# A change to a kernel

A Trainium2 kernel in raw Bass. Each change is traced through the code before it is run; then its result is given, and at the end why.

## The inputs

From the reference program:

~~~python
D_MODEL = 1024
BATCH = 1
SEQ = 128
DEPTH = 4
DEC_BATCH = 1
DEC_SEQ = 256
PAST_LEN = 128
GRID_W = 64
N_MIXERS = 3
N_ATTN_LAYERS = (DEPTH + 2) // 3
N_POOL_LAYERS = (DEPTH + 1) // 3
N_RET_LAYERS = DEPTH // 3
HEAD_DIM = 128
N_HEADS = D_MODEL // HEAD_DIM
N_KV_HEADS = 2
Q_BLOCK = 128
ROPE_THETA = 10000.0
POOL_WINDOWS = (2, 4, 8, 16)
POOL_GROUP = D_MODEL // 4
RET_HEADS = 8
RET_DK = D_MODEL // RET_HEADS
RET_DV = 2 * RET_DK
RET_CHUNK = 128
N_GROUPS = 4
EXPERTS_PER_GROUP = 4
N_EXPERTS = N_GROUPS * EXPERTS_PER_GROUP
D_EXPERT = 256
TOP_K_IN_GROUP = 2
EPS = 1e-6
kernel_name = 'hybrid_diffusion_trunk_step'
~~~

The reference program's inputs, by name, type and shape:

~~~text
x_prompt: float32 [1, 128, 1024]
x_sample: float32 [1, 256, 1024]
cache_k: float32 [1, 2, 128, 2, 128]
cache_v: float32 [1, 2, 128, 2, 128]
state_ret: float32 [1, 1, 2, 8, 128, 256]
c: float32 [1, 1024]
c_ctx: float32 [1024]
norm1: float32 [4, 1024]
norm2: float32 [4, 1024]
w_ada: float32 [4, 1024, 6144]
b_ada: float32 [4, 6144]
attn_w_qkv: float32 [2, 1024, 1536]
attn_q_norm: float32 [2, 128]
attn_k_norm: float32 [2, 128]
attn_w_o: float32 [2, 1024, 1024]
pool_w: float32 [1, 4, 256, 256]
pool_scale: float32 [1, 1024]
ret_w_in: float32 [1, 1024, 6144]
ret_decay_logit: float32 [1, 2, 8]
ret_norm: float32 [1, 2048]
ret_w_out: float32 [1, 2048, 1024]
moe_w_router_g: float32 [4, 1024, 4]
moe_b_router_g: float32 [4, 4]
moe_w_router_e: float32 [4, 1024, 16]
moe_b_router_e: float32 [4, 16]
moe_w_gate: float32 [4, 16, 1024, 256]
moe_w_up: float32 [4, 16, 1024, 256]
moe_w_down: float32 [4, 16, 256, 1024]
norm_f: float32 [1024]
~~~

## The kernel

This version passes the check below. Parts that the changes do not touch are left out, as marked.

~~~python
from contextlib import ExitStack
import numpy as np
D = 1024
KD = D // 128
SEQ, DEC, PAST = 128, 256, 128
TILES = (SEQ + DEC) // 128
T = TILES * 128
COND = (0, 1, 1)
DEPTH = 4
HEADS, KV, HD = 8, 2, 128
NQKV = (HEADS + 2 * KV) * HD
NQK = HEADS + KV
RH, RK, RV = 8, 128, 256
GROUPS, PER = 4, 4
EXPERTS = GROUPS * PER
FE = 256
CAP = 64
SLOTS = 2 * CAP
# ... lines 19 to 24 left out
EPS = 1e-6
# ... lines 26 to 31 left out
def shape_constants():
    p = np.arange(128, dtype=np.float32)
    ident = np.eye(128, dtype=np.float32)
# ... lines 35 to 50 left out
    scale = np.float32(RK ** -0.5)
# ... lines 52 to 59 left out
    rope = np.stack([np.stack([cos, cos], 2), np.stack([-sin, sin], 2)], 1).reshape(2, 128, 2 * 128)
    rope = np.ascontiguousarray(rope.transpose(1, 0, 2))
# ... lines 62 to 67 left out
def build_trunk(nc, A, O, depth=DEPTH):
    import concourse.bass as bass
    from concourse import mybir
    F, R, I32 = mybir.dt.float32, mybir.dt.float32r, mybir.dt.int32
    ALU, ACT, AX = mybir.AluOpType, mybir.ActivationFunctionType, mybir.AxisListType
    ds = bass.ds
    PE, V, S, G = nc.tensor, nc.vector, nc.scalar, nc.gpsimd
    size = lambda shape: 4 * int(np.prod(shape))
# ... lines 76 to 81 left out
    def keep(name, shape, dt=F):
        return place(name, shape, dt)[0]
# ... lines 84 to 90 left out
    gate_bc = keep("gate_bc", [2, D])
    tmp_at = top[0]
    tmp = keep("residual_term", [2, 512])
    mraw = keep("ada_raw", [DEPTH, 48, 2])
    mods = keep("mods", [48, 2])
    kb = keep("const_base", [3 * 128 + 2 + 4 + QUADS - 1 + 64 + STEPS + EXPERTS * EXPERTS + UNITS + 2 * EXPERTS])
    vecs = keep("vector_rows", [3, 128])
    vT = keep("vectors", [96 + 192])
    cond32 = keep("cond_columns", [KD, 32])
    wr = keep("router_weights", [DEPTH, KD, 32])
# ... lines 101 to 107 stand in the diff
    unit_ids = keep("unit_experts", [DEPTH, UNITS], I32)
# ... lines 109 to 115 stand in the diff
    def region(*items, start=base):
        out, at = [], start
        for name, shape, *dt in items:
            t, at = place(name, shape, *(dt or [F]), at=at)
# ... lines 120 to 129 stand in the diff
    (oT, qT), _ = region(("oT", [HEADS, T]), ("qT", [HEADS, T]))
    (hp, win_a, win_b, icnt), _ = region(("h_padded", [KD, PW]), ("win_a", [2, PW]), ("win_b", [2, PW]),
                                         ("inv_count", [4, PW]), start=mix0)
    (uT,), dn_end = region(("pool_u", [KD, PW]), start=dn2_at)
    assert dn_end <= dn2_at + 2 * size([2, D])
    (yTo, rMT), dn_end = region(("yT_odd", [RH, T]), ("ret_mask", [RH, 128]), start=dn2_at)
# ... lines 136 to 147 stand in the diff
    assert dn_end <= dn_at + 2 * size([2, D])
    (yTe,), _ = region(("yT_even", [RH, T]))
    (hlo,), _ = region(("h_lo", [TILES, D], R))
# ... lines 151 to 158 stand in the diff
                                   start=mod_at)
    assert hg_end <= mod_at + size([4, D])
    (ofin,), _ = region(("y_final", [TILES, D]), start=mix0)
    y_rows = nc.dram_tensor("y_by_slot", (EXPERTS * CAP + UNITS * SUB, D), F, kind="Internal").ap()
    ident, tri, iota = kb[:, 0:128], kb[:, 128:256], kb[:, 256:384]
# ... lines 164 to 167 left out
    hpow, quad, at = kb[:, at:at + 32], kb[:, at + 32:at + 64], at + 64
# ... lines 169 to 173 left out
    ps = [nc.alloc_psum_tensor(f"bank{i}", [128, 512], F) for i in range(8)]
    sems = {}
    def sem(name):
        if name not in sems:
            sems[name] = nc.alloc_semaphore(name)
        return sems[name]
# ... lines 180 to 228 left out
    def atleast(eng, name, n):
        eng.wait_ge(sem(name), n + CREDIT.get(name, 0))
# ... lines 231 to 282 left out
        for half in range(2):
# ... lines 284 to 291 left out
    def _(sp):
# ... lines 293 to 326 left out
        for l in range(depth):
# ... lines 328 to 338 left out
            if l % 3 == 2:
# ... lines 340 to 353 left out
                sp.wait_ge(sem("ret_y"), RH)
# ... lines 355 to 415 left out
            sp.dma_start(dst, ofin[:, t, :]).then_inc(sem("stored"), 16)
        sp.wait_ge(sem("stored"), 16 * TILES)
# ... lines 418 to 429 stand in the diff
            last = PE.matmul(ps[bank][:, q * 128:(q + 1) * 128],
# ... lines 431 to 445 stand in the diff
        for kk in range(2):
# ... lines 447 to 482 left out
    def pe_attention(pe, l):
        f, a = first_panel["mix", l], l // 3
        def turn(heads, banks):
            for h in heads:
                b = ps[banks[h % len(banks)]]
                done = NQK * a + h
                if h - heads[0] >= len(banks):
                    pe.wait_ge(sem("qkT_sb"), done + 1 - len(banks))
                for t in range(TILES):
                    last = PE.transpose(b[:, t * 128:(t + 1) * 128], qkv[:, t, h * HD:(h + 1) * HD], ident)
                if h >= HEADS:
                    last = PE.transpose(b[:, 384:512], ckv[:, 0, (h - HEADS) * HD:(h - HEADS + 1) * HD], ident)
                last.then_inc(sem("qkT_ps"), 1)
# ... lines 496 to 499 left out
        pe.wait_ge(sem("hT_dve"), KD // 2 * (2 * l + 1))
        pe.wait_ge(sem("hT_act"), KD // 2 * (2 * l + 1))
        for i in range(3):
            panel_landed(pe, f + i)
            if i == 1 and l:
                pe.wait_ge(sem("gate_bc"), 4 * (2 * l + 1))
            if i == 2:
                pe.wait_ge(sem("qkv_sb"), 9 * a + 3)
            for t in range(TILES):
                pe_project(pe, f + i, t, KD, lambda k, t: hT[:, k, t * 128:(t + 1) * 128], (0, 4, 0)[i] + t)
                if l or i or t:
                    ada_turn(FIRST_ADA + 3 * i + t)
# ... lines 512 to 521 stand in the diff
        turn(range(0, HEADS), (4, 5, 6))
        if l == 0:
# ... lines 524 to 532 stand in the diff
        pe.wait_ge(sem("qk_ready"), 3 * TILES * (a + 1))
        turn(range(HEADS, NQK), (0, 1))
        pe.wait_ge(sem("qkT_sb"), NQK * (a + 1))
        def scores(h):
# ... lines 537 to 539 left out
            PE.matmul(ps[b0][:, 0:128], qT[:, h, 0:128], kT[:, g, 0:128], start=True, stop=True)
            PE.matmul(ps[b0][:, 128:512], qT[:, h, 128:256], kT[:, g, 128:512], start=True, stop=True)
# ... lines 542 to 589 left out
            pe_static_columns(pe, STATIC_ADA - 1)
# ... lines 591 to 598 stand in the diff
            for t in range(TILES):
# ... lines 600 to 606 left out
    def pe_retention(pe, l):
        f = first_panel["mix", l]
# ... lines 609 to 616 stand in the diff
                pe.wait_ge(sem(f"ada_landed{2 + j}"), 48 * (STATIC_ADA // 2) + 48 * h)
# ... lines 618 to 646 left out
        def mix(h):
# ... lines 648 to 674 left out
            PE.matmul(ps[5][:, 0:256], rqb[:, 1, :], rs0[:, 1, :], start=False, stop=True).then_inc(sem("ret_O_ps"), 1)
# ... lines 676 to 697 left out
        for half in range(2):
# ... lines 699 to 709 left out
    def pe_route(pe, l):
        n = 2 * l + 1
        pe.wait_ge(sem("hT_dve"), KD // 2 * (n + 1))
        pe.wait_ge(sem("hT_act"), KD // 2 * (n + 1))
        pe.wait_ge(sem("router_pad"), 1)
        pe.wait_ge(sem("router_landed"), 64 * DEPTH)
        for kk in range(2):
            for g in range(4):
# ... lines 718 to 728 stand in the diff
            PE.matmul(ps[2][:, t * 16:(t + 1) * 16], tri, asg[:, t, :], start=True, stop=t == 0)
            for u in range(t):
                PE.matmul(ps[2][:, t * 16:(t + 1) * 16], ones[:], asg[:, u, :], start=False, stop=u == t - 1)
# ... lines 732 to 738 stand in the diff
                last = PE.matmul(ps[half][:], Pm[:, j, t, :], part[:, t, half * 512:half * 512 + 512],
                                 start=t == 0 and n == 0, stop=t == TILES - 1 and n == 1)
        last.then_inc(sem(signal), 1)
    def pe_gathered_T(pe, signal):
        for k in range(KD):
            last = PE.transpose(ps[k // 4][:, (k % 4) * 128:(k % 4) * 128 + 128],
                                hgt[:].rearrange("p (c k) -> p k c", k=KD)[:, k, :], ident)
# ... lines 746 to 801 left out
        for half in range(2):
# ... lines 803 to 821 left out
        for half in range(2):
# ... lines 823 to 833 left out
    def _(pe):
        pe.wait_ge(sem("vec_landed"), 32)
        pe.wait_ge(sem("const_landed"), 16)
        for a in range(3):
            last = PE.transpose(ps[0][:, a * 96:(a + 1) * 96], vecs[0:96, a, :], ident[0:96, 0:96])
# ... lines 839 to 844 left out
        for l in range(depth):
# ... lines 846 to 859 stand in the diff
                pe_row(pe, l, q)
# ... lines 861 to 864 left out
        pe.wait_ge(sem("rstd"), TILES * (2 * depth + 1))
        for half in range(2):
# ... lines 867 to 878 left out
    def _(dve):
        step = Order(dve, "dve_step")
# ... lines 881 to 898 left out
        def ada_mod(l, idx, p, bank=4):
            atleast(dve, "ada_col", idx + 1)
# ... lines 901 to 916 stand in the diff
                    last = V.tensor_scalar(hT_out(l, sub, k, c), src, mod_col(1 + 3 * sub, k, c),
                                           mod_col(3 * sub, k, c), ALU.mult, ALU.add)
                last.then_inc(sem("hT_dve"), 1)
        def residual(l, order):
            b = prj_base[l] + (3 * TILES if l % 3 == 0 else 0)
            dve.wait_ge(sem("gate_bc"), 4 * (2 * l + 1))
            for m in range(2 * TILES):
# ... lines 924 to 929 left out
                V.tensor_tensor(tmp[:, m % 2, :], ps[3 * half + t][:], gate_bc[:, COND[t], half * 512:half * 512 + 512],
                                ALU.mult).then_inc(sem("mix_term"), 1)
        def attention(l):
# ... lines 933 to 937 left out
            for i, (h0, h1) in enumerate(((0, 4), (4, 8), (8, NQK))):
# ... lines 939 to 949 left out
                for t in range(TILES):
# ... lines 951 to 966 left out
                    V.tensor_tensor(qkv[:, t, o], qkv[:, t, o], ropet[:, o], ALU.add).then_inc(sem("qk_ready"), 1)
# ... lines 968 to 971 left out
            def maxima(h):
# ... lines 973 to 978 left out
                V.tensor_scalar(mx[:, 2 + h % 2, :], mx[:, h % 2, :], -float(HD) ** -0.5, None, ALU.mult).then_inc(sem("neg_max"), 1)
# ... lines 980 to 995 left out
        def pool(l):
            dve.wait_ge(sem("pool_pads"), 1)
            dve.wait_ge(sem("hT_dve"), KD // 2 * (2 * l + 1))
            dve.wait_ge(sem("hT_act"), KD // 2 * (2 * l + 1))
            dve.wait_ge(sem("count_landed"), 16)
            for g, win in enumerate(WINDOWS):
# ... lines 1002 to 1012 left out
                V.tensor_tensor(uT[:, 2 * g:2 * g + 2, PAD:PW - PAD], dst[:, :, PAD:PW - PAD],
                                hp[:, 2 * g:2 * g + 2, PAD:PW - PAD], ALU.subtract).then_inc(sem("pool_u"), 1)
                dve.wait_ge(sem("pool_u"), g + 1)
        def decay_tables():
# ... lines 1017 to 1033 left out
            for h in range(RH):
# ... lines 1035 to 1037 left out
                V.tensor_tensor(rMT[:, h, :], rMT[:, h, :], rof[:, h % 2, 0:128], ALU.add).then_inc(sem("mask_done"), 1)
        def retention(l):
            decay_tables()
            dve.wait_ge(sem("mask_exp"), 2 * RH + 1)
            dve.wait_ge(sem("mask_done"), RH)
            with dve.Fori(0, RH) as h:
                step.enter(h, 5)
                dve.wait_ge(sem("ret_qkv"), h + 1)
                V.tensor_copy(rqkv[:, 1, :], ps[1][:]).then_inc(sem("ret_in_sb"), 1)
# ... lines 1047 to 1052 left out
                V.tensor_copy(rqT[:], ps[5][:, 0:T]).then_inc(sem("ret_T_sb"), 1)
# ... lines 1054 to 1082 left out
                V.tensor_tensor(rof[:], rof[:], rg[:], ALU.mult).then_inc(sem("ret_y"), 1)
# ... lines 1084 to 1094 left out
        def route(l):
# ... lines 1096 to 1123 left out
            for t in range(TILES):
                last = V.tensor_tensor(asg[:, t, :].rearrange("p (g e) -> p g e", g=4),
# ... lines 1126 to 1135 stand in the diff
        counted, excl = rt[:, 480:544], rt[:, 544:560]
        def units(l):
# ... lines 1138 to 1151 left out
            step(V.tensor_scalar(ids, ids, -1.0, float(EXPERTS), ALU.mult, ALU.add))
            step(V.tensor_scalar(ids, ids, float(EXPERTS - 1), None, ALU.min))
# ... lines 1154 to 1158 left out
            step(V.tensor_tensor(uprod, b(excl), numbers, ALU.is_gt))
            step(V.tensor_tensor(ue[:], ue[:], uprod, ALU.subtract))
# ... lines 1161 to 1166 stand in the diff
            step(V.tensor_reduce(rank_u[:, t, :], uprod, AX.X, ALU.add))
            step(V.tensor_tensor(rank_u[:, t, :], rank_u[:, t, :], first, ALU.subtract))
# ... lines 1169 to 1178 left out
        def token_slots(l):
# ... lines 1180 to 1195 left out
            step(last)
            for i, oh in enumerate((oh1, oh2)):
# ... lines 1198 to 1213 stand in the diff
                last = V.tensor_tensor(Pm[:, j, t, :].rearrange("p (s c) -> p s c", s=units_n),
                                       iota[:, 0:width].unsqueeze(1).broadcast_to([128, units_n, width]),
# ... lines 1216 to 1237 left out
        def row(l, q):
# ... lines 1239 to 1244 left out
            V.tensor_tensor(act[:], ps[2][:, FE:2 * FE], silu[:], ALU.mult).then_inc(sem("row_act"), 1)
# ... lines 1246 to 1248 left out
        def more(n, p):
# ... lines 1250 to 1252 left out
            V.tensor_tensor(act[:], ps[2][:, FE:2 * FE], silu[:], ALU.mult).then_inc(sem("o_act"), 1)
        def combine(l):
            for t in range(TILES):
# ... lines 1256 to 1258 left out
                term = V.tensor_tensor(ytok[:, 1, t, :], ytok[:, 1, t, :], gate_bc[:, COND[t], :], ALU.mult)
# ... lines 1260 to 1264 left out
        dve.wait_ge(sem("vT_ps"), 1)
        V.memset(cond32[:], 0.0)
# ... lines 1267 to 1273 stand in the diff
                collect(0, 0, FIRST_ADA)
                finish_mods(0, (0, 1))
# ... lines 1276 to 1281 left out
            elif l % 3 == 1:
                pool(l)
            else:
                retention(l)
            residual(l, step)
# ... lines 1287 to 1296 stand in the diff
            units(l)
            shares(l)
            for q in range(ROWS):
# ... lines 1300 to 1302 left out
                elif q <= TILES:
                    unit_ranks(q - 1)
            more_quads(dve, more, passes, l)
            dve.wait_ge(sem("gate_bc"), 4 * (2 * l + 2))
# ... lines 1307 to 1313 stand in the diff
            for half in range(2):
                o = slice(half * 512, half * 512 + 512)
                last = V.scalar_tensor_tensor(ofin[:, t, o], x[:, t, o], rstd[:, t:t + 1], ps[4 + half][:], ALU.mult, ALU.mult)
            last.then_inc(sem("final_ready"), 1)
    @block.scalar
    def _(act_e):
        e = act_e
        step = Order(e, "act_step")
        def sum_squares(n):
# ... lines 1323 to 1348 stand in the diff
                for c, src in enumerate((ps[k % 4][:, 0:128], ps[k % 4][:, 128:T])):
# ... lines 1350 to 1366 stand in the diff
            S.activation(mpan[:], ps[bank][:, 0:ADA_N], ACT.Copy).then_inc(sem("ada_evac"), 1)
        def attention(l):
            a = l // 3
            e.dma_start(ckv[:, 0, :], A["cache_k"][0, a].rearrange("s h d -> s (h d)")).then_inc(sem("cache_landed"), 16)
            e.dma_start(ckv[:, 1, :], A["cache_v"][0, a].rearrange("s h d -> s (h d)")).then_inc(sem("cache_landed"), 16)
            e.dma_start(gqk[:, 0, :], A["attn_q_norm"][a:a + 1, :].broadcast_to([128, HD])).then_inc(sem("attn_landed"), 16)
            e.dma_start(gqk[:, 1, :], A["attn_k_norm"][a:a + 1, :].broadcast_to([128, HD])).then_inc(sem("attn_landed"), 16)
            e.dma_start(rope[:], A["k_rope"]).then_inc(sem("attn_landed"), 32)
            def panel_rows(i):
                for t in range(TILES):
                    e.wait_ge(sem("proj_done"), prj_base[l] + 3 * i + t + 1)
                    S.activation(qkv[:, t, i * 512:(i + 1) * 512], ps[(0, 4, 0)[i] + t][:], ACT.Copy).then_inc(sem("qkv_sb"), 1)
                    if l == 0:
# ... lines 1380 to 1388 stand in the diff
                    e.dma_start(y_rows[SLOTS * (ROWS + p):SLOTS * (ROWS + p + 1), :], tmp[:].rearrange("p a n -> p (a n)"))\
                        .then_inc(sem("zeros_stored"), 16)
# ... lines 1391 to 1398 stand in the diff
                if h < HEADS:
                    S.activation(qT[:, h, :], b[:, 0:T], ACT.Copy).then_inc(sem("qkT_sb"), 1)
                else:
                    S.activation(kT[:, h - HEADS, 0:128], b[:, 0:128], ACT.Copy)
                    S.activation(kT[:, h - HEADS, 128:256], b[:, 384:512], ACT.Copy)
                    S.activation(kT[:, h - HEADS, 256:512], b[:, 128:384], ACT.Copy).then_inc(sem("qkT_sb"), 1)
            e.dma_start(O["new_cache_k"][0, a].rearrange("s h d -> s (h d)"), qkv[:, 0, HEADS * HD:NQK * HD])\
                .then_inc(sem("cache_stored"), 16)
            e.dma_start(O["new_cache_v"][0, a].rearrange("s h d -> s (h d)"), qkv[:, 0, NQK * HD:])\
                .then_inc(sem("cache_stored"), 16)
            def soft(h):
# ... lines 1410 to 1414 left out
                for u, (src, lo, hi) in enumerate(units):
                    S.activation(prob[:, h % 2, lo:hi], src, ACT.Exp, bias=stat[:, 6 + 3 * (h % 2) + u:7 + 3 * (h % 2) + u],
                                 scale=float(HD) ** -0.5, accum_out=stat[:, 12 + 3 * (h % 2) + u:13 + 3 * (h % 2) + u])\
                        .then_inc(sem("prob"), 1)
            def probs_T(h):
# ... lines 1420 to 1423 left out
                S.activation(probT[:, h % 2, 0:512], ps[4][:], ACT.Copy).then_inc(sem("probT_sb"), 1)
                e.wait_ge(sem("probT_ps"), 2 * n + 2)
                S.activation(probT[:, h % 2, 512:896], ps[5][:, 0:384], ACT.Copy).then_inc(sem("probT_sb"), 1)
# ... lines 1427 to 1429 left out
            for h in range(HEADS):
# ... lines 1431 to 1439 left out
                S.activation(oT[:, h, :], ps[6][:, 0:T], ACT.Copy).then_inc(sem("oT_sb"), 1)
                if l == 0:
                    ada_copy(20 + 3 * h, 7)
            if l == 0:
                for idx in range(42, STATIC_ADA):
# ... lines 1445 to 1451 stand in the diff
            e.wait_ge(sem("decay_in"), 1)
            S.activation(rsm[:, 32:48], rsm[:, 16:32], ACT.Exp).then_inc(sem("decay_exp"), 1)
            e.wait_ge(sem("log_decay"), 1)
            lgc = lambda d, h: rsm[:, 96 + 8 * d + h:97 + 8 * d + h]
            for h in range(RH):
                if h >= 2:
                    e.wait_ge(sem("mask_done"), h - 1)
                S.activation(rMT[:, h, :], kret[:, 0:128], ACT.Exp, scale=lgc(0, h)).then_inc(sem("mask_exp"), 1)
                S.activation(rof[:, h % 2, 0:128], kret[:, 256:384], ACT.Exp, scale=lgc(1, h)).then_inc(sem("mask_exp"), 1)
# ... lines 1461 to 1464 left out
            S.activation(rsm[:, 128:144], rsm[:, 96:112], ACT.Exp, scale=128.0).then_inc(sem("mask_exp"), 1)
            st_in, st_out = A["state_ret"], O["new_state_ret"]
            e.wait_ge(sem("mask_done"), RH)
            with e.Fori(0, RH) as h:
                atleast(e, "ret_O_ps", h)
                e.dma_start(rs0[:], st_in[0, 0, :, ds(h, 1)].rearrange("a o k v -> k (a o) v")).then_inc(sem("state_in"), 16)
                e.wait_ge(sem("ret_qkv"), h + 1)
                for t in (0, 2):
                    S.activation(rqkv[:, t, :], ps[t][:], ACT.Copy).then_inc(sem("ret_in_sb"), 1)
                e.wait_ge(sem("ret_gate"), h + 1)
                S.activation(rg[:, 0:2, :], ps[3][:].rearrange("p (t v) -> p t v", t=2), ACT.Silu)
                S.activation(rg[:, 2, :], ps[4][:, 0:256], ACT.Silu).then_inc(sem("ret_gate_sb"), 1)
                e.wait_ge(sem("ret_T_ps"), h + 1)
                S.activation(rkT[:], ps[6][:, 0:T], ACT.Copy).then_inc(sem("ret_T_sb"), 1)
                e.wait_ge(sem("ret_U_ps"), h + 1)
                atleast(e, "state_stored", 16 * h)
                S.activation(rso[:], ps[5][:].rearrange("p (a v) -> p a v", a=2), ACT.Copy).then_inc(sem("ret_state_out"), 1)
                e.wait_ge(sem("ret_state_out"), h + 1)
                e.dma_start(st_out[0, 0, :, ds(h, 1)].rearrange("a o k v -> k (a o) v"), rso[:]).then_inc(sem("state_stored"), 16)
# ... lines 1484 to 1486 left out
                for c in range(2):
                    e.wait_ge(sem("ret_yT_ps"), 2 * h + c + 1)
                    S.activation((yTe, yTo)[c][:, ds(h, 1), :].rearrange("p o t -> p (o t)"), ps[6 - c][:, 0:T], ACT.Copy)\
                        .then_inc(sem("ret_yT_sb"), 1)
        def route(l):
# ... lines 1492 to 1501 stand in the diff
            n = ROWS * l + q
# ... lines 1503 to 1505 left out
            S.activation(hgt[:, 0:512], ps[0][:], ACT.Copy).then_inc(sem("row_hgt_act"), 1)
        def row_turned(l, q):
# ... lines 1508 to 1511 left out
            S.activation(hg[:, q % 2, 0:4, :], ps[0][:].rearrange("p (k s) -> p k s", k=4), ACT.Copy).then_inc(sem("row_hg_act"), 1)
        def row(l, q):
# ... lines 1514 to 1517 left out
            S.activation(silu[:], ps[2][:, 0:FE], ACT.Silu).then_inc(sem("row_silu"), 1)
# ... lines 1519 to 1523 left out
            S.activation(actT[:], ps[3][:, 0:256].rearrange("p (c s) -> p c s", c=2), ACT.Copy).then_inc(sem("row_actT_sb"), 1)
            if rows_of(l, q):
                e.wait_ge(sem(f"y_stored{par}"), 16 * rows_of(l, q))
            for half in range(2):
                e.wait_ge(sem("row_down"), 2 * n + half + 1)
                S.activation(ybuf[:, par, half * 512:half * 512 + 512], ps[6 + half][:], ACT.Copy).then_inc(sem("row_y"), 1)
# ... lines 1530 to 1532 left out
            e.dma_start(y_rows[SLOTS * q:SLOTS * q + SLOTS, :], ybuf[:, par, :]).then_inc(sem(f"y_stored{par}"), 16)
        def more(n, p):
            atleast(e, "o_gather", 2 * n + 2)
            S.activation(hgt[:, 0:512], ps[0][:], ACT.Copy)
            S.activation(hgt[:, 512:1024], ps[1][:], ACT.Copy).then_inc(sem("o_hgt"), 1)
            atleast(e, "o_hT", n + 1)
            S.activation(hg[:, 1, 0:4, :], ps[0][:].rearrange("p (k s) -> p k s", k=4), ACT.Copy)
            S.activation(hg[:, 1, 4:8, :], ps[1][:].rearrange("p (k s) -> p k s", k=4), ACT.Copy).then_inc(sem("o_hg"), 1)
            atleast(e, "o_gateup", n + 1)
            S.activation(silu[:], ps[2][:, 0:FE], ACT.Silu).then_inc(sem("o_silu"), 1)
            atleast(e, "o_actT", n + 1)
            S.activation(actT[:], ps[3][:, 0:256].rearrange("p (c s) -> p c s", c=2), ACT.Copy).then_inc(sem("o_actT_sb"), 1)
            atleast(e, "o_down", n + 1)
            S.activation(ybuf[:, 1, 0:512], ps[6][:], ACT.Copy)
            S.activation(ybuf[:, 1, 512:1024], ps[7][:], ACT.Copy).then_inc(sem("o_y"), 1)
            atleast(e, "o_y", n + 1)
            e.dma_start(y_rows[ds(SLOTS * ROWS + SLOTS * p, SLOTS), :], ybuf[:, 1, :]).then_inc(sem("o_stored"), 16)
            atleast(e, "o_stored", 16 * n + 16)
        def scale_rows(l):
            for t in range(TILES):
                e.wait_ge(sem(f"y_gathered{t}"), 32 * (l + 1))
                S.activation(ytok[:, 0, t, :], ytok[:, 0, t, :], ACT.Copy, scale=rt[:, 403 + t:404 + t]).then_inc(sem("y_scaled"), 1)
# ... lines 1555 to 1561 left out
        S.activation(cond32[:, :, 1], vT[:, 88:96], ACT.Silu).then_inc(sem("cond_ready"), 1)
# ... lines 1563 to 1568 left out
        for l in range(depth):
            norm(l, 0)
            if l:
                gate(2 * l)
            if l % 3 == 0:
# ... lines 1574 to 1582 stand in the diff
            row_gathered(l, 0)
# ... lines 1584 to 1593 left out
    def _(pool):
        for name, c in CREDIT.items():
# ... lines 1596 to 1603 stand in the diff
            pool.wait_ge(sem("y_stored0"), 16 * 5 * (l + 1))
            pool.wait_ge(sem("y_stored1"), 16 * 4 * (l + 1))
            for t in range(TILES):
                for a in range(2):
                    G.indirect_dma_start(ytok[:, a, t, :], None, y_rows[:],
                                         bass.IndirectOffsetOnAxis(slot_of_token[:, a, t:t + 1], 0)).then_inc(sem(f"y_gathered{t}"), 16)
            for t in range(TILES - 1):
                pool.wait_ge(sem("moe_term"), (TILES - 1) * l + t + 1)
                G.tensor_tensor(x[:, t, :], x[:, t, :], ytok[:, 1, t, :], ALU.add).then_inc(sem(f"moe_added{t}"), 1)
        G.memset(wr[:, :, :, 20:32], 0.0).then_inc(sem("router_pad"), 1)
        G.memset(tmp[:], 0.0).then_inc(sem("zeros"), 1)
        pool.wait_ge(sem("const_landed"), 16)
        for l in range(depth):
            a = l // 3
            inverse_root(2 * l)
            if l % 3 == 0:
                for i, (h0, h1) in enumerate(((0, 4), (4, 8), (8, NQK))):
                    pool.wait_ge(sem("qk_ms"), 3 * a + i + 1)
                    G.tensor_tensor(stat[:, 64 + 3 * h0:64 + 3 * h1], stat[:, 32 + 3 * h0:32 + 3 * h1],
                                    hpow[:, 0:3 * (h1 - h0)], ALU.pow).then_inc(sem("qk_rstd"), 1)
# ... lines 1624 to 1627 left out
            else:
                with pool.Fori(0, RH) as h:
                    pool.wait_ge(sem("ret_var"), h + 1)
                    G.tensor_tensor(rsm[:, 176:179], rsm[:, 172:175], hpow[:, 0:3], ALU.pow).then_inc(sem("ret_rstd"), 1)
            for m in range(2 * TILES):
                half, t = m // TILES, m % TILES
                o = slice(half * 512, half * 512 + 512)
# ... lines 1635 to 1643 stand in the diff
_INS = ["x_prompt", "x_sample", "cache_k", "cache_v", "state_ret", "w_ada", "b_ada", "attn_w_qkv", "attn_q_norm",
        "attn_k_norm", "attn_w_o", "pool_w", "ret_w_in", "ret_decay_logit", "ret_norm", "ret_w_out",
        "moe_w_router_g", "moe_b_router_g", "moe_w_router_e", "moe_b_router_e", "moe_w_gate", "moe_w_up", "moe_w_down"]
_OUTS = {"y_prompt": (1, SEQ, D), "y_sample": (1, DEC, D), "new_cache_k": (1, 2, SEQ, KV, HD),
         "new_cache_v": (1, 2, SEQ, KV, HD), "new_state_ret": (1, 1, 2, RH, RK, RV)}
# ... lines 1649 to 1657 left out
    feeds, A, O = {}, {}, {}
    for n, a in arrays.items():
        feeds["in_" + n] = a
        A[n] = nc.dram_tensor("in_" + n, a.shape, mybir.dt.from_np(a.dtype), kind="ExternalInput").ap()
# ... lines 1662 to 1666 left out
~~~

## The check

Each version is built for the chip and then run in the instruction-level simulator with its race detector on. The run must end, and the outputs must be finite and agree with the reference within bounds. A version can fail by a data race, a semaphore race, a deadlock, NaN or inf, wrong values, a read of memory that it has not written, or a refusal by the build. The simulator fills memory that was never written with NaN and refuses most reads of bytes that still belong to an earlier tile.

## Change 1, to the kernel above

~~~diff
--- before.py
+++ after.py
@@ -101,7 +101,7 @@
     rb = keep("router_bias", [DEPTH, 20])
     mpan = keep("ada_panel_rows", [ADA_N])
     ssq = keep("sum_squares", [4])
-    msq = keep("mean_squares", [4])
+    diag = keep("rstd_diagonal", [TILES, 128])
     rstd = keep("rstd", [4])
     rankm = keep("rank_in_expert", [TILES, EXPERTS])
     extra = keep("more_quads", [2 * DEPTH], I32)
@@ -109,7 +109,7 @@
     slot_of_token = keep("slot_of_token", [2, TILES], I32)
     ones = keep("ones", [128])
     mod_at = top[0]
-    mod_bc = keep("mod_bc", [4, D])
+    keep("gather_place", [4, D])
     lpart = keep("logit_parts", [T])
     rt = keep("route_scratch", [640])
     base = top[0]
@@ -120,10 +120,11 @@
             out.append(t)
         assert at <= nc.sbuf_usable_end, (at, nc.sbuf_usable_end)
         return out, at
-    (xn, hT), mix0 = region(("xn", [TILES, D]), ("hT", [KD, T]))
-    (qkv, kT, ckv, rope, gqk, stat), att0 = region(
+    (sqx, _, _, hT), mix0 = region(("squares", [D]), ("unused", [D]), ("unused2", [D]), ("hT", [KD, T]))
+    (qkv, kT, ckv, rope), att0 = region(
         ("qkv", [TILES, NQKV]), ("kT", [KV, 512]), ("cache_rows", [2, KV * HD]), ("rope_tab", [2, 256]),
-        ("qk_gain", [2, HD]), ("attn_stat", [96]), start=mix0)
+        start=mix0)
+    (gqk, stat), _ = region(("qk_gain", [2, HD]), ("attn_stat", [96]), start=mod_at)
     (prob, probT), dn_end = region(("prob", [2, 896]), ("probT", [2, 896]), start=dn2_at)
     assert dn_end <= dn2_at + 2 * size([2, D])
     (sqv, ropet), _ = region(("qk_sq", [NQK * HD]), ("rope_t", [NQK * HD]), start=dn2_at)
@@ -136,12 +137,12 @@
     assert dn_end <= dn2_at + 2 * size([2, D])
     (rqT, rkT), tmp_end = region(("ret_qT", [T]), ("ret_kT", [T]), start=tmp_at)
     assert tmp_end <= tmp_at + size([2, 512])
-    (rqkv, rg, rkd, rqf, rqb, rST, rs0, rs1, rso, rof, kret,
-     rsm), _ = region(
+    (rqkv, rg, rkd, rqf, rqb, rST, rs0, rs1, rso, rof, kret), _ = region(
         ("ret_qkv_sb", [TILES, 512]), ("ret_gate", [TILES, RV]), ("ret_k_decayed", [4, RK]),
         ("ret_q_fwd", [2, 128]), ("ret_q_bwd", [2, 128]), ("ret_scoresT", [TILES, 128]),
         ("ret_state_in", [2, RV]), ("ret_state_mid", [2, RV]), ("ret_state_out", [2, RV]),
-        ("ret_o", [TILES, RV]), ("k_ret_sb", [6 * 128 + 2]), ("ret_small", [192]), start=mix0)
+        ("ret_o", [TILES, RV]), ("k_ret_sb", [6 * 128 + 2]), start=mix0)
+    (rsm,), _ = region(("ret_small", [192]), start=mod_at)
     rq, rk, rv = rqkv[:, :, 0:RK], rqkv[:, :, RK:2 * RK], rqkv[:, :, 2 * RK:512]
     (rnorm, rdf, rdb), dn_end = region(("ret_gain", [RH, RV]), ("ret_dec_f", [RH, 128]), ("ret_dec_b", [RH, 128]),
                                        start=dn_at)
@@ -151,8 +152,8 @@
     (ybuf, ue, rank_u), y_end = region(("y_rows", [2, D]), ("unit_expert_hot", [UNITS, EXPERTS]), ("unit_rank", [TILES, UNITS]),
                                        start=base + size([TILES, D]))
     assert y_end <= mix0
-    (htok, hhi, silu, act, actT), _ = region(
-        ("h_tok", [TILES, D]), ("h_hi", [TILES, D], R), ("silu", [FE]), ("act", [FE]), ("actT", [2, SLOTS]), start=mix0)
+    (silu, act, actT, hhi), _ = region(("silu", [FE]), ("act", [FE]), ("actT", [2, SLOTS]), ("h_hi", [TILES, D], R),
+                                       start=mix0 + size([TILES, D]) - size([4, FE]))
     (ytok,), _ = region(("y_of_token", [2, TILES, D]), start=mix0)
     uprod = lpart[:, 0:UNITS * EXPERTS].rearrange("p (u e) -> p u e", e=EXPERTS)
     (hgt, hg, Pm), hg_end = region(("h_gathered", [D]), ("hT_gathered", [2, KD, SLOTS]), ("P", [2, TILES, SLOTS], R),
@@ -418,12 +419,18 @@
         sp.wait_ge(sem("cache_stored"), 32 * ((depth + 2) // 3))
         atleast(sp, "state_stored", 16 * RH)
     def pe_norm(pe, n):
-        pe.wait_ge(sem("xn_ready"), TILES * (n + 1))
-        for k in range(KD):
-            if k >= 4:
-                pe.wait_ge(sem(("hT_dve", "hT_act")[k % 2]), KD // 2 * n + (k - 4) // 2 + 1)
-            for t in range(TILES):
-                last = PE.transpose(ps[k % 4][:, t * 128:(t + 1) * 128], xn[:, t, k * 128:(k + 1) * 128], ident)
+        def turn(t, k):
+            return PE.matmul(ps[k % 4][:, t * 128:(t + 1) * 128], x[:, t, k * 128:(k + 1) * 128], diag[:, t, :], start=True, stop=True)
+        for t in range(TILES):
+            pe.wait_ge(sem("diag"), TILES * n + t + 1)
+            for k in range(4):
+                last = turn(t, k)
+                if t == TILES - 1:
+                    last.then_inc(sem("hT_ps"), 1)
+        for k in range(4, KD):
+            pe.wait_ge(sem(("hT_dve", "hT_act")[k % 2]), KD // 2 * n + (k - 4) // 2 + 1)
+            for t in range(TILES):
+                last = turn(t, k)
             last.then_inc(sem("hT_ps"), 1)
     def pe_broadcast(bank, v, c, half):
         for q in range(4):
@@ -431,15 +438,10 @@
                              mods[:, v * KD + 4 * half + q, c:c + 1].broadcast_to([128, 128]), ident,
                              start=True, stop=True)
         return last
-    def pe_gate_bc(pe, n, v, bank0=4):
+    def pe_gate_bc(pe, n, v, banks):
         for c in range(2):
             for half in range(2):
-                pe_broadcast(bank0 + 2 * c + half, v, c, half).then_inc(sem("gate_ps"), 1)
-    def pe_mod_bc(pe, l, bank0=4):
-        for i in range(8):
-            if i >= 4:
-                pe.wait_ge(sem("mod_bc"), 8 * l + i - 3)
-            pe_broadcast(bank0 + i % 4, (4, 3)[i // 4], (i // 2) % 2, i % 2).then_inc(sem("mod_ps"), 1)
+                pe_broadcast(banks[2 * c + half], v, c, half).then_inc(sem("gate_ps"), 1)
     def pe_ada_product(pe, idx, src, bank=4):
         atleast(pe, "ada_evac", idx)
         atleast(pe, "ada_mod", idx)
@@ -512,10 +514,7 @@
                 else:
                     pe_static_product(pe, FIRST_ADA)
         pe.wait_ge(sem("qkv_sb"), 9 * a + 6)
-        if l:
-            pe_mod_bc(pe, l)
-            pe.wait_ge(sem("mod_bc"), 8 * (l + 1))
-        else:
+        if l == 0:
             ada_turn(15)
         pe.wait_ge(sem("cache_landed"), 32 * (a + 1))
         pe.wait_ge(sem("qk_ready"), 3 * TILES * a + 2 * TILES)
@@ -524,9 +523,7 @@
             pe_static_columns(pe, 15)
             pe.wait_ge(sem("mods_ready"), 2)
             pe.wait_ge(sem("qkv_sb"), 9 * a + 9)
-            pe_mod_bc(pe, l, 0)
-            pe.wait_ge(sem("mod_bc"), 8)
-            pe_gate_bc(pe, 0, 2, 0)
+            pe_gate_bc(pe, 0, 2, (0, 1, 2, 3))
             pe.wait_ge(sem("gate_bc"), 4)
             pe_static_product(pe, 16)
             ada_turn(17)
@@ -591,8 +588,6 @@
     def pe_pool(pe, l):
         f = first_panel["mix", l]
         pe.wait_ge(sem("gate_bc"), 4 * (2 * l + 1))
-        pe_mod_bc(pe, l)
-        pe.wait_ge(sem("mod_bc"), 8 * (l + 1))
         panel_landed(pe, f)
         for half in range(2):
             pe.wait_ge(sem("pool_u"), 2 * half + 2)
@@ -609,8 +604,6 @@
         pe.wait_ge(sem("hT_dve"), KD // 2 * (2 * l + 1))
         pe.wait_ge(sem("hT_act"), KD // 2 * (2 * l + 1))
         pe.wait_ge(sem("gate_bc"), 4 * (2 * l + 1))
-        pe_mod_bc(pe, l)
-        pe.wait_ge(sem("mod_bc"), 8 * (l + 1))
         def ada_steps(h):
             idx = (l + 1) * ADA_P + 2 * h
             def product(j):
@@ -718,11 +711,20 @@
                 last = PE.matmul(ps[2][32 * g:32 * g + 32, 0:T], wr[:, l, 2 * g + kk, :], hT[:, 2 * g + kk, :],
                                  start=kk == 0, stop=kk == 1)
         last.then_inc(sem("logit_parts_ps"), 1)
+        def tokens(m):
+            half, t = divmod(m, TILES)
+            for k in range(4):
+                last = PE.transpose(ps[(4, 5, 6, 7, 0, 1)[m]][:, k * 128:(k + 1) * 128],
+                                    hT[:, 4 * half + k, t * 128:(t + 1) * 128], ident)
+            last.then_inc(sem("h_tokens"), 1)
+        for m in range(TILES):
+            tokens(m)
         pe.wait_ge(sem("logit_parts"), l + 1)
         for t in range(TILES):
             last = PE.matmul(ps[3][:, t * 20:(t + 1) * 20], lpart[:, t * 128:(t + 1) * 128], quad[:, 0:20], start=True, stop=True)
         last.then_inc(sem("logits"), 1)
-        pe_gate_bc(pe, n, 5)
+        for m in range(TILES, 2 * TILES):
+            tokens(m)
         pe.wait_ge(sem("assigned"), l + 1)
         asg = rt[:, 96:96 + TILES * EXPERTS].rearrange("p (t e) -> p t e", t=TILES)
         for t in range(TILES):
@@ -732,7 +734,6 @@
         for t in range(TILES):
             last = PE.matmul(ps[2][:, 48:64], ones[:], asg[:, t, :], start=t == 0, stop=t == TILES - 1)
         last.then_inc(sem("ranks"), 1)
-        pe.wait_ge(sem("gate_bc"), 4 * (n + 1))
     def pe_gather(pe, j, half, signal):
         for t in range(TILES):
             for n, part in enumerate((hhi, hlo)):
@@ -846,14 +847,18 @@
             pe.wait_ge(sem("mods_ready"), l + 2 if l else 1)
             pe_norm(pe, 2 * l)
             if l:
-                pe_gate_bc(pe, 2 * l, 2)
+                pe_gate_bc(pe, 2 * l, 2, (4, 5, 6, 7))
             (pe_attention, pe_pool, pe_retention)[l % 3](pe, l)
             if l == 0:
                 atleast(pe, "ada_mod", STATIC_ADA)
+            pe.wait_ge(sem("mix_term"), 6 * l + 3)
+            pe_gate_bc(pe, 2 * l + 1, 5, (0, 1, 2, 6))
+            pe.wait_ge(sem("gate_bc"), 4 * (2 * l + 2))
             pe_norm(pe, 2 * l + 1)
             pe_route(pe, l)
-            pe.wait_ge(sem("h_lo"), TILES * (l + 1))
+            pe.wait_ge(sem("h_lo"), 2 * TILES * l + TILES)
             pe_row_gather(pe, l, 0, 0)
+            pe.wait_ge(sem("h_lo"), 2 * TILES * (l + 1))
             pe_row_gather(pe, l, 0, 1)
             pe_row_T(pe, l, 0)
             for q in range(ROWS):
@@ -901,16 +906,14 @@
             V.tensor_tensor(mraw[:, l, ds(3 * p, 3), :], ps[bank][:, ADA_N:ADA_N + 6].rearrange("q (c o) -> q c o", c=3),
                             biasT[:, ds(l * 48 + 3 * p, 3)].unsqueeze(2).broadcast_to([128, 3, 2]), ALU.add)\
                 .then_inc(sem("ada_mod"), 1)
-        def mean_square(n):
-            for t in range(TILES):
-                dve.wait_ge(sem("ssq"), TILES * n + t + 1)
-                V.tensor_scalar(msq[:, t:t + 1], ssq[:, t:t + 1], 1.0 / D, EPS, ALU.mult, ALU.add).then_inc(sem("msq"), 1)
+        def diagonals(n):
+            for t in range(TILES):
+                dve.wait_ge(sem("rstd"), TILES * n + t + 1)
+                V.tensor_scalar(diag[:, t, :], ident, rstd[:, t:t + 1], float(D) ** 0.5, ALU.mult, ALU.mult).then_inc(sem("diag"), 1)
         def norm(l, sub):
             n = 2 * l + sub
             if n:
-                mean_square(n)
-            if sub == 1:
-                token_major(l, 0)
+                diagonals(n)
             for k in range(0, KD, 2):
                 dve.wait_ge(sem("hT_ps"), KD * n + k + 1)
                 for c, src in enumerate((ps[k % 4][:, 0:128], ps[k % 4][:, 128:T])):
@@ -1126,10 +1129,10 @@
                                        ohg[:, t, :].unsqueeze(2).broadcast_to([128, 4, 4]),
                                        les2[:, t, :].unsqueeze(1).broadcast_to([128, 4, 4]), ALU.mult)
             last.then_inc(sem("assigned"), 1)
-            dve.wait_ge(sem("h_hi"), TILES * (l + 1))
-            V.tensor_tensor(hlo[:, 2, :], htok[:, 2, :], hhi[:, 2, :].bitcast(F), ALU.subtract).then_inc(sem("h_lo"), 1)
             step(V.tensor_tensor(ein[:, :, 0:4], lg[:, :, 0:4], b4(gmax), ALU.subtract))
             V.tensor_tensor(ein[:, :, 4], m2, m1, ALU.subtract).then_inc(sem("route_exp_in"), 1)
+            for m in range(TILES):
+                low_part(l, m)
             dve.wait_ge(sem("ranks"), l + 1)
             step(V.scalar_tensor_tensor(rk16, ps[2][:, 0:48].rearrange("p (t e) -> p t e", t=TILES), 1.0, asg, ALU.add, ALU.mult))
             step(V.tensor_scalar(rankm[:], rk16, -1.0, None, ALU.add))
@@ -1161,6 +1164,11 @@
             step(V.tensor_tensor(uprod, ue[:], b(excl), ALU.mult))
             step(V.tensor_reduce(first, uprod, AX.X, ALU.add))
             step(V.scalar_tensor_tensor(first, first, -float(SUB), unit_first, ALU.mult, ALU.add))
+        def low_part(l, m):
+            half, t = divmod(m, TILES)
+            o = slice(half * 512, half * 512 + 512)
+            dve.wait_ge(sem("h_hi"), 2 * TILES * l + m + 1)
+            V.tensor_tensor(hlo[:, t, o], ps[(4, 5, 6, 7, 0, 1)[m]][:], hhi[:, t, o].bitcast(F), ALU.subtract).then_inc(sem("h_lo"), 1)
         def unit_ranks(t):
             first = rt[:, 600:600 + UNITS]
             step(V.tensor_tensor(uprod, ue[:], rankm[:, t, :].unsqueeze(1).broadcast_to([128, UNITS, EXPERTS]), ALU.mult))
@@ -1198,16 +1206,6 @@
                 step(V.tensor_tensor(les2, oh, les, ALU.mult))
                 step(V.tensor_reduce(picked[:, i, :], les2, AX.X, ALU.add))
             V.tensor_copy(slot_of_token[:], picked).then_inc(sem("slots_known"), 1)
-        def token_major(l, t):
-            if t == 0:
-                if l % 3 == 0:
-                    dve.wait_ge(sem("cache_stored"), 32 * (l // 3 + 1))
-                elif l % 3 == 2:
-                    atleast(dve, "state_stored", 16 * RH)
-                dve.wait_ge(sem("mod_bc"), 8 * (l + 1))
-            dve.wait_ge(sem("xn_ready"), TILES * (2 * l + 1) + t + 1)
-            step(V.tensor_tensor(htok[:, t, :], xn[:, t, :], mod_bc[:, COND[t], :], ALU.mult))
-            V.tensor_tensor(htok[:, t, :], htok[:, t, :], mod_bc[:, 2 + COND[t], :], ALU.add).then_inc(sem("h_tok"), 1)
         def place(j, table, u, units_n, signal):
             width = SLOTS // units_n
             for t in range(TILES):
@@ -1267,7 +1265,8 @@
         V.memset(ones[:], 1.0)
         V.tensor_copy(vT[:], ps[0][:, 0:288]).then_inc(sem("vT_sb"), 1)
         dve.wait_ge(sem("vT_sb"), 1)
-        mean_square(0)
+        V.tensor_scalar(vT[:, 72:80], vT[:, 72:80], float(D) ** 0.5, None, ALU.mult)
+        diagonals(0)
         passes = []
         for l in range(depth):
             if l == 0:
@@ -1287,10 +1286,10 @@
             if l == 0:
                 collect(2, 0, ADA_P)
             norm(l, 1)
-            token_major(l, 1)
-            token_major(l, 2)
             route(l)
             row_place(l, 0)
+            for m in range(TILES, 2 * TILES):
+                low_part(l, m)
             step(V.tensor_copy(counted, ps[2][:, 0:64]))
             row_gathered(l, 0)
             row_turned(l, 0)
@@ -1307,7 +1306,6 @@
             dve.wait_ge(sem("mix_added"), 6 * (l + 1))
             combine(l)
         n = 2 * depth
-        mean_square(n)
         dve.wait_ge(sem("rstd"), TILES * (n + 1))
         dve.wait_ge(sem("normf_ps"), 1)
         for t in range(TILES):
@@ -1323,26 +1321,22 @@
             if n == 0:
                 e.wait_ge(sem("x_landed"), 32)
             if n:
-                e.wait_ge(sem("msq"), TILES * n)
+                e.wait_ge(sem("rstd"), TILES * n)
             for t in range(TILES):
                 if n % 2:
                     e.wait_ge(sem("mix_added"), 6 * (n // 2) + TILES + t + 1)
                 elif n:
                     e.wait_ge(sem(f"moe_added{t}"), n // 2)
-                squares = xn[:, t, :] if n % 2 == 0 else \
+                squares = sqx[:] if n % 2 == 0 else \
                     (kT.rearrange("p g s -> p (g s)"), hp[:, 0:4].rearrange("p k s -> p (k s)"),
                      rqkv[:, 0:2].rearrange("p t n -> p (t n)"))[n // 2 % 3][:, 0:D]
-                if n % 2 and t:
+                if t:
                     e.wait_ge(sem("ssq"), TILES * n + t)
                 S.activation(squares, x[:, t, :], ACT.Square, accum_out=ssq[:, t:t + 1]).then_inc(sem("ssq"), 1)
         def norm(l, sub):
             n = 2 * l + sub
             if n:
                 sum_squares(n)
-            e.wait_ge(sem("ssq"), TILES * (n + 1))
-            for t in range(TILES):
-                e.wait_ge(sem("rstd"), TILES * n + t + 1)
-                S.activation(xn[:, t, :], x[:, t, :], ACT.Copy, scale=rstd[:, t:t + 1]).then_inc(sem("xn_ready"), 1)
             e.wait_ge(sem("mods_ready"), l + 2 if n else 1)
             for k in range(1, KD, 2):
                 e.wait_ge(sem("hT_ps"), KD * n + k + 1)
@@ -1350,17 +1344,12 @@
                     last = S.activation(hT_out(l, sub, k, c), src, ACT.Identity, bias=mod_col(3 * sub, k, c),
                                         scale=mod_col(1 + 3 * sub, k, c))
                 last.then_inc(sem("hT_act"), 1)
-        def gate(n, bank0=4):
+        def gate(n, banks=(4, 5, 6, 7)):
             for c in range(2):
                 for half in range(2):
                     e.wait_ge(sem("gate_ps"), 4 * n + 2 * c + half + 1)
-                    S.activation(gate_bc[:, c, half * 512:half * 512 + 512], ps[bank0 + 2 * c + half][:], ACT.Copy)\
+                    S.activation(gate_bc[:, c, half * 512:half * 512 + 512], ps[banks[2 * c + half]][:], ACT.Copy)\
                         .then_inc(sem("gate_bc"), 1)
-        def mod_copies(l, bank0=4):
-            for i in range(8):
-                e.wait_ge(sem("mod_ps"), 8 * l + i + 1)
-                S.activation(mod_bc[:, i // 2, (i % 2) * 512:(i % 2) * 512 + 512], ps[bank0 + i % 4][:], ACT.Copy)\
-                    .then_inc(sem("mod_bc"), 1)
         def ada_copy(idx, bank=4):
             e.wait_ge(sem("ada_product"), idx + 1)
             atleast(e, "ada_col", idx)
@@ -1380,9 +1369,7 @@
                         ada_copy(FIRST_ADA + 3 * i + t, 7)
             for i in range(3):
                 panel_rows(i)
-            if l:
-                mod_copies(l)
-            else:
+            if l == 0:
                 ada_copy(15, 7)
                 e.wait_ge(sem("zeros"), 1)
                 for p in range(QUADS - 1):
@@ -1391,8 +1378,7 @@
             for h in range(NQK):
                 b = ps[4 + h % 3] if h < HEADS else ps[h % 2]
                 if h == HEADS and l == 0:
-                    mod_copies(l, 0)
-                    gate(0, 0)
+                    gate(0, (0, 1, 2, 3))
                     ada_copy(16, 7)
                     ada_copy(17, 7)
                 e.wait_ge(sem("qkT_ps"), NQK * a + h + 1)
@@ -1445,7 +1431,6 @@
                     ada_copy(idx, 7)
         def retention(l):
             kr = A["k_ret"]
-            mod_copies(l)
             e.dma_start(kret[:], kr).then_inc(sem("ret_const"), 16)
             e.dma_start(rsm[:, 0:16], A["ret_decay_logit"].rearrange("l a h -> l (a h)").broadcast_to([128, 16])).then_inc(sem("ret_const"), 16)
             e.dma_start(rnorm[:].rearrange("p h v -> p (h v)"), A["ret_norm"].broadcast_to([128, RH * RV])).then_inc(sem("ret_const"), 16)
@@ -1492,10 +1477,10 @@
             n = 2 * l + 1
             e.wait_ge(sem("logit_parts_ps"), l + 1)
             S.activation(lpart[:], ps[2][:, 0:T], ACT.Copy).then_inc(sem("logit_parts"), 1)
-            for t in range(TILES):
-                e.wait_ge(sem("h_tok"), TILES * l + t + 1)
-                S.activation(hhi[:, t, :], htok[:, t, :], ACT.Copy).then_inc(sem("h_hi"), 1)
-            gate(n)
+            for m in range(2 * TILES):
+                half, t = divmod(m, TILES)
+                e.wait_ge(sem("h_tokens"), 2 * TILES * l + m + 1)
+                S.activation(hhi[:, t, half * 512:half * 512 + 512], ps[(4, 5, 6, 7, 0, 1)[m]][:], ACT.Copy).then_inc(sem("h_hi"), 1)
             e.wait_ge(sem("route_exp_in"), l + 1)
             S.activation(rt[:, 385:400], rt[:, 370:385], ACT.Exp).then_inc(sem("route_exp"), 1)
         def row_gathered(l, q):
@@ -1574,9 +1559,10 @@
                 attention(l)
             elif l % 3 == 1:
                 e.dma_start(icnt[:], A["k_cnt"].rearrange("(o g) w -> o g w", o=1).broadcast_to([128, 4, PW])).then_inc(sem("count_landed"), 16)
-                mod_copies(l)
             else:
                 retention(l)
+            e.wait_ge(sem("mix_term"), 6 * (l + 1))
+            gate(2 * l + 1, (0, 1, 2, 6))
             norm(l, 1)
             route(l)
             S.preload_act_table(ACT.Silu)
@@ -1596,8 +1582,8 @@
             pool.sem_inc(sem(name), c)
         def inverse_root(n):
             for t in range(TILES):
-                pool.wait_ge(sem("msq"), TILES * n + t + 1)
-                G.tensor_tensor(rstd[:, t:t + 1], msq[:, t:t + 1], hpow[:, 0:1], ALU.pow).then_inc(sem("rstd"), 1)
+                pool.wait_ge(sem("ssq"), TILES * n + t + 1)
+                G.scalar_tensor_tensor(rstd[:, t:t + 1], ssq[:, t:t + 1], D * EPS, hpow[:, 0:1], ALU.add, ALU.pow).then_inc(sem("rstd"), 1)
         def combine(l):
             pool.wait_ge(sem("slots_known"), l + 1)
             pool.wait_ge(sem("rows_done"), l + 1)
@@ -1635,9 +1621,6 @@
                 pool.wait_ge(sem("mix_term"), 6 * l + m + 1)
                 G.tensor_tensor(x[:, t, o], x[:, t, o], tmp[:, m % 2, :], ALU.add).then_inc(sem("mix_added"), 1)
             inverse_root(2 * l + 1)
-            for t in range(2):
-                pool.wait_ge(sem("h_hi"), TILES * l + t + 1)
-                G.tensor_tensor(hlo[:, t, :], htok[:, t, :], hhi[:, t, :].bitcast(F), ALU.subtract).then_inc(sem("h_lo"), 1)
             combine(l)
         inverse_root(2 * depth)
     ctx.close()
~~~

### Trace

1. Hunks in order.
- `msq` becomes `diag` [TILES,128]; `mod_bc` becomes the unnamed 16 KiB `gather_place`.
- `xn` becomes `sqx` plus two spacers; `gqk`, `stat` and `rsm` move to `mod_at`.
- `htok` is gone; `silu, act, actT, hhi` start at `mix0 + 12288 - 4096`.
- `pe_norm` multiplies `x` by `diag` into banks 0-3.
- `pe_gate_bc` and `gate` take a bank list; `pe_mod_bc`, `mod_copies` and all their waits go.
- `pe_route` gains `tokens(m)` into banks (4,5,6,7,0,1), semaphore `h_tokens`; its gate broadcast moves before the second norm, banks (0,1,2,6).
- The first gather waits `h_lo` at 6l+3, its second half at 6l+6.
- DVE: `diagonals` replaces `mean_square`; `low_part` replaces `token_major` and Pool's subtractions; `vT[:, 72:80]` is scaled.
- ACT: `sum_squares` waits on `rstd`; `hhi` is copied from PSUM in six parts. Pool: `inverse_root` reads `ssq` through `scalar_tensor_tensor`.

2. Arithmetic of the norm. Is the scale kept? `rstd` is (ssq + D·EPS)^-0.5 if `hpow` holds -0.5, and `diag` multiplies by sqrt(D), giving (ssq/D + EPS)^-0.5. The TensorE page of the Trainium skill says a matmul gives `lhsT.T @ rhs`, so `x` block transposed times the diagonal is the scaled transpose. The final norm lacks sqrt(D), and `vT[:, 72:80]` is scaled for that; which vector sits there is in left-out lines. Operands are SBUF fp32, and Pool touches only SBUF.

3. Order of the norm. For n=1, t=0, `ssq` waits `mix_added` at 4: m=0 and m=3 are added, so both halves of x tile 0 are final. Then `ssq` 4, `rstd` 4, `diag` 4, and PE proceeds. For t=2 the wait is 6. Is `ssq` overwritten early? ACT waits `rstd` at TILES*n, so Pool has read the earlier values. `diag` is rewritten only after a new `rstd`, which hangs on residual terms made from later PE work. Each `start=True` matmul stands alone in its columns, so clearing the bank's bits harms nothing.

4. Moved gate, l=0. PE waits `mix_term` 3, so DVE has left banks 0, 1 and 2; bank 6 was last the attention output, copied to `oT` before the projection. ACT waits `mix_term` 6 before overwriting `gate_bc`, so residual has read it. PE waits `gate_bc` 8 before the norm writes banks 0-3. From PE, DVE's residual needs only work that PE issued earlier, so there is no cycle. Counts are 4 per gate, n=0 then n=1, as waited.

5. Buffers at `mod_at`. `gqk` plus `stat` are 1024+384 bytes and `rsm` 768, inside 16384. At l=3 ACT issues the gain DMA after `norm(3,0)`, which waited `moe_added` for every tile; the MoE work on `hgt` precedes that. Closed by `e.wait_ge(sem(f"moe_added{t}"), n // 2)`.

6. MoE layout. `silu` begins at mix0+8192; `silu`, `act` and `actT` take 1024 each; `hhi` occupies 11264 to 23552. `ytok` covers 0 to 24576, now including `silu` and `actT`. Pool's `rows_done` wait precedes the gathers; its increment is left out, but the gathers also need every stored row, so it has to follow the last use. No failure is shown there.

7. Removed waits of `token_major`. Among them were `cache_stored` 32·(l//3+1) and `state_stored` at 16·RH. Does anything new rely on them? In retention the offsets are rqkv 0, rg 6144, rkd 9216, rqf 11264, rqb 12288, rST 13312, rs0 14848, rs1 16896, rso 18944 to 20992. `hhi` offset 7680 is the end of tile 1, and 8192 to 9728 is the head of tile 2, so m=2 (tile 2, half 0) and m=4 write `rso` bytes.

8. The loop waits `atleast(e, "state_stored", 16 * h)`: at h=0 none, at h=4 64, at h=7 112. The eighth store is issued after that and reaches 128. ACT goes on to the gate, the norm and `route`, whose printed waits are `mix_term`, `gate_ps`, `h_tokens` and the like; none is `state_stored`. The only other printed wait for 128 is SP's at the end. The DMA page says only the full completion count shows that the data has moved, so reading `rso` is unordered with ACT's write of `hhi`. At l=0 the cache stores read qkv bytes 4096 to 6144, and Pool's gather into `ytok[:, 0, 1, :]` (4096 to 8192) has no printed wait on `cache_stored` itself. Lines left out could hold one, though the deleted wait was the printed one.

9. Token banks at l=0. `tokens(0..2)` fill 4, 5, 6; `tokens(3..5)` fill 7, 0, 1. Banks 4 and 5 were left by residual terms 4 and 5, bank 6 by the gate, and 0 and 1 by `logit_parts`' predecessors, the hT copies. ACT copies `hhi` parts 0 to 5; DVE in `route` does `low_part` 0 to 2, bringing `h_lo` to 3. These writes are ordered.

10. Who empties banks 0 and 1? `low_part(l, 4)` reads bank 0 and `low_part(l, 5)` bank 1, both after `row_place(l, 0)` in DVE order:
`for m in range(TILES, 2 * TILES): low_part(l, m)`.
PE waits `sem("h_lo"), 2 * TILES * l + TILES`, which is 3, then runs `pe_row_gather(pe, l, 0, 0)`. `pe_gather` writes `ps[half]`, so half 0 writes bank 0, and ACT's `row_gathered` indeed reads `ps[0]` as the first half of `hgt`.

11. Does a wait inside `pe_row_gather` save it? Its body is left out. It needs `Pm`, whose placing signal DVE gives in `row_place`, before parts 3 to 5. The part counter for part 4 is `h_lo` 5, and only the next line waits 6, for half 1. Thus after the placing signal PE may write bank 0 while DVE is still at part 3 (bank 7) or reading part 4 from bank 0. Half 1 into bank 1 is guarded by 6. The PSUM page says TensorE writing and VectorE reading one bank and quadrant at once is a collision, and the bytes themselves are overwritten as well. At l=1 the values are 9 and 12, with the same gap.

12. Weighing. The bank 0 overlap arises in layer 0 and in every layer: two accesses, a PE write and a DVE read, with no printed order between them. The `rso` store against `hhi` at l=2 is a further unordered pair. Wrong values could follow from the overwritten tokens, but the race detector should meet the unordered access first. No deadlock or build fault was found in the printed lines. The forecast is a data race, first on PSUM bank 0.

Verdict before the run: it fails with a data race (chance of passing: 6 in 100).

### Result

The version was refused by the build.

~~~text
ValueError: I-12760: Engine Pool is invalid for TensorScalarPtr instruction. Must be DVE. A scalar_tensor_tensor runs only on the Vector engine (DVE), and the compiler refuses the program. Use nc.vector.scalar_tensor_tensor
  line 1647, in kernel: build_trunk(nc, A, O)
  line 1579, in build_trunk: @block.gpsimd
  line 1604, in _: inverse_root(2 * l)
  line 1586, in inverse_root: G.scalar_tensor_tensor(rstd[:, t:t + 1], ssq[:, t:t + 1], D * EPS, hpow[:, 0:1], ALU.add, ALU.pow).then_inc(sem("rstd"), 1)
~~~

## Trying a fix

The message refuses Pool's `G.scalar_tensor_tensor` in `inverse_root`; that instruction runs only on DVE. The changed line fuses the addition of D * EPS with the power, formerly DVE's `tensor_scalar` and Pool's `tensor_tensor`. No other printed Pool line uses it. The repair here puts both operations in a form that Pool has: two `tensor_tensor` instructions, the constant in the spare fourth column of `ssq` and a wait between dependent instructions. This keeps the chain on Pool, as the change intended.

The trace's other findings would remain, so they are mended too. For step 11, bank 0 still holds part 4 at `h_lo` 6l+3; PE must wait for 6l+5. For step 8, DVE takes back the deleted waits on `cache_stored` and `state_stored`, before the second norm.

~~~diff
--- before.py
+++ after.py
@@ -857,5 +857,5 @@
             pe_norm(pe, 2 * l + 1)
             pe_route(pe, l)
-            pe.wait_ge(sem("h_lo"), 2 * TILES * l + TILES)
+            pe.wait_ge(sem("h_lo"), 2 * TILES * l + 2 * TILES - 1)
             pe_row_gather(pe, l, 0, 0)
             pe.wait_ge(sem("h_lo"), 2 * TILES * (l + 1))
@@ -1286,4 +1286,8 @@
             if l == 0:
                 collect(2, 0, ADA_P)
+            if l % 3 == 0:
+                dve.wait_ge(sem("cache_stored"), 32 * (l // 3 + 1))
+            elif l % 3 == 2:
+                atleast(dve, "state_stored", 16 * RH)
             norm(l, 1)
             route(l)
@@ -1584,5 +1588,7 @@
             for t in range(TILES):
                 pool.wait_ge(sem("ssq"), TILES * n + t + 1)
-                G.scalar_tensor_tensor(rstd[:, t:t + 1], ssq[:, t:t + 1], D * EPS, hpow[:, 0:1], ALU.add, ALU.pow).then_inc(sem("rstd"), 1)
+                G.tensor_tensor(ssq[:, t:t + 1], ssq[:, t:t + 1], ssq[:, TILES:TILES + 1], ALU.add).then_inc(sem("msq"), 1)
+                pool.wait_ge(sem("msq"), TILES * n + t + 1)
+                G.tensor_tensor(rstd[:, t:t + 1], ssq[:, t:t + 1], hpow[:, 0:1], ALU.pow).then_inc(sem("rstd"), 1)
         def combine(l):
             pool.wait_ge(sem("slots_known"), l + 1)
@@ -1599,4 +1605,6 @@
         G.memset(wr[:, :, :, 20:32], 0.0).then_inc(sem("router_pad"), 1)
         G.memset(tmp[:], 0.0).then_inc(sem("zeros"), 1)
+        G.memset(ssq[:, TILES:TILES + 1], D * EPS).then_inc(sem("eps_ready"), 1)
+        pool.wait_ge(sem("eps_ready"), 1)
         pool.wait_ge(sem("const_landed"), 16)
         for l in range(depth):
~~~

Pool then issues only forms that it already uses. ACT rewrites `ssq` only after `rstd`, so the in-place sum is safe, and column 3 has no printed writer. `h_lo` 6l+5 means that part 4 has left bank 0; DVE reaches it without needing the gather. DVE's waits order `hhi` and `ytok` behind the stores. The risk is a further race among the many moved buffers and banks, hidden by the refusal, perhaps in left-out lines. Chance of passing: 58 in 100.

The patched version passed the check.

The run confirms that the build takes the `tensor_tensor` pair and that the patched version passes; it was not run on a chip. The refusal is cured and Pool's direct path from `ssq` kept. Given up: the first gather's overlap with parts 3 and 4, the removal of DVE's two store waits, and the single fused instruction on Pool. The order added for bank 0 and the stores was tested only together; ACT before its `hhi` copies could wait on `state_stored` instead. The spare `ssq` column rests partly on left-out lines, and so does the need for the added order: the body of `pe_row_gather`, for one, is not printed.

## Why change 1 failed

An instruction kind has to be legal on its engine, whatever memory its operands lie in; here the builder decides that, and its message states the rule. Before the change, the Vector engine applied the mean and EPS to form `msq`, and Pool took only the power, in a two-input form that the builder accepted. That split protected these lines.

The trace in hindsight. Step 2 went wrong. It checked the algebra and closed legality with "Pool touches only SBUF", as if legal memory made an instruction legal for the engine. The diff prints the old `G.tensor_tensor` beside the new instruction, and the changed kind needed a check against the builder's rule for Pool. Step 12's "No deadlock or build fault was found" missed the fault, and its forecast of a data race was false: the build refused the program before any run could meet one.

The possible races of steps 8, 10 and 11 were not run in the refused version. Steps 10 and 11 hold on the printed lines: part 4 could still be in bank 0 when `h_lo` 3 released the first gather, unless the left-out body of `pe_row_gather` waits longer. The patched version closes that gap and the `rso` pair of step 8, but no run shows either of them failing.

To carry over. When a change issues a new kind of instruction on an engine, check that the builder accepts that kind on that engine, separately from operand memory. Here `scalar_tensor_tensor` is refused on Pool.
